# Two transformer layers: gated feed-forward, three-branch attention mixer, feed-forward, final norm

A Trainium2 kernel in raw Bass, and a series of changes to it. Each change is traced through the code, then its result is given.

Each of the `DEPTH` = 2 layers runs `ffn`, `mixer` and `ffn` in per-engine programs inside one block, and only semaphores order the engines. SP streams weight slabs into `raw`; the scalar engine writes the rounded part `whi`, and the tensor engine forms its weight products as three matmuls over high and low parts into the eight banks of `ps`. The vector engine handles residuals and most elementwise work, and Pool computes `rstd` by a power step in `norm`. At the end the vector engine writes the four parts of the final `x`, each one half of a row tile, in `LAST_ORDER`, the scalar engine squares each part into `last_ms`, `mean_square` sums a row tile into `msq`, and Pool raises it to -0.5 into `rstd`. In this tail `last_rstd` counts 1 to 4 in strict alternation of the vector engine and Pool, because the vector engine waits for 2 before it runs `mean_square(1)`.

## The inputs

The reference program's inputs, by name, type and shape:

~~~text
x: float32 [1, 256, 1024]
ffn1_norm: float32 [2, 1024]
ffn1_w_gate: float32 [2, 1024, 2816]
ffn1_w_up: float32 [2, 1024, 2816]
ffn1_w_down: float32 [2, 2816, 1024]
mix_norm: float32 [2, 1024]
w_in: float32 [2, 1024, 5852]
cmp_pos_k: float32 [2, 32, 64]
cmp_w1_k: float32 [2, 2048, 128]
cmp_w2_k: float32 [2, 128, 64]
cmp_pos_v: float32 [2, 32, 64]
cmp_w1_v: float32 [2, 2048, 128]
cmp_w2_v: float32 [2, 128, 64]
w_branch_a: float32 [2, 256, 1024]
w_branch_b: float32 [2, 256, 1024]
w_branch_c: float32 [2, 512, 1024]
w_out: float32 [2, 1024, 1024]
ffn2_norm: float32 [2, 1024]
ffn2_w_gate: float32 [2, 1024, 2816]
ffn2_w_up: float32 [2, 1024, 2816]
ffn2_w_down: float32 [2, 2816, 1024]
final_norm: float32 [1024]
~~~

## The kernel

This version passes the check below. Parts that the changes do not touch are left out, as marked.

~~~python
from contextlib import ExitStack
import numpy as np
import concourse.bass as bass
from concourse import mybir
F32 = mybir.dt.float32
F32R = mybir.dt.float32r
BF16 = mybir.dt.bfloat16
ALU = mybir.AluOpType
ACT = mybir.ActivationFunctionType
AX_X = mybir.AxisListType.X
ds = bass.ds
P = 128
SEQ, D, DFF, DEPTH = 256, 1024, 2816, 2
NT = SEQ // P
KD = D // P
HD = 64
EPS = 1e-6
ATT_SCALE = HD ** -0.5
IDX_SCALE = (4 * HD) ** -0.5
TOPK = SEQ // 4
NCMP, CMP_STRIDE, CMP_BLOCK = 15, 16, 32
CPAD = 16
BIG = 1e30
FILL = -3.0e38
TAKEN = -3.4e38
A_Q, A_K, A_V, I_Q, I_K, I_W = 0, 256, 320, 384, 640, 704
B_Q, B_K, B_V, C_Q = 708, 964, 1220, 1476
C_KC, C_VC, C_KS, C_VS, C_KW, C_VW, C_G, M_G = 1988, 2116, 2244, 2372, 2500, 2628, 2756, 2780
NPROJ = M_G
LASTU = NPROJ - 5 * 512
SLAB = 2048
FSTEP = 256
NSTEP = DFF // FSTEP
FFN_SLABS = 3 * NSTEP
MIX_SLABS = 33
LAYER_SLABS = 2 * FFN_SLABS + MIX_SLABS
M_LAST = ((10, 0, 3), (11, 3, 3), (12, 6, 2))
M_BR, M_WO = 25, 29
QBLK = {"A": 0, "I": 2, "B": 4, "R": 6}
KBLK = {"A": 0, "I": 1, "B": 2, "S": 4, "W": 6}
NQB, NKB, NRB = 10, 8, 18
ROPE = {
# ... lines 43 to 49 left out
FILLS = [((0, 1), ("qs", 0), ("qs", 1)), ((2, 3), ("k", 0), ("q", 2)), ((4, 5), ("q", 3), ("k", 1)),
# ... lines 51 to 53 left out
NFILL = len(FILLS) + 2
T1 = 5
SCORE_ORDER = [(1, 0), (0, 1), (3, 0), (2, 1), (1, 1), (0, 0), (3, 1), (2, 0)]
PAIRS = ["I", "C", "B", "S0", "W0", "S1", "W1", "A"]
ENDS = ["B", "W0", "W1", "A"]
SLOTS = [0, 1, 2, 3, 4, 5, 6, None, 7, None]
def pair_at(e):
    return SLOTS[e] if 0 <= e < len(SLOTS) else None
LAST_ORDER = [0, 2, 1, 3]
V_STEPS = 220
SETUP_WARM, SETUP_G = 1, 18
def build(nc, x_in, ffn1_w_gate, ffn1_w_up, ffn1_w_down, w_in, cmp_w1_k, cmp_w2_k, cmp_w1_v, cmp_w2_v,
# ... lines 66 to 68 left out
    with ctx:
        def sb(name, shape, dt=F32):
            return ctx.enter_context(nc.sbuf_tensor(name, shape, dt))
        def sem(name):
            return ctx.enter_context(nc.semaphore(name))
# ... lines 74 to 106 left out
        rtmp = prob[:, 0, 0:NT * 8 * HD].rearrange("p (t h c) -> p t h c", t=NT, h=8)
        xg = gr[:, D:3 * D].rearrange("p (m c) -> p m c", m=4)
        last_ms = sb("last_ms", [P, 2 * NT])
        warm = sb("warm", [P, 1])
# ... lines 111 to 123 left out
        mhalf = sb("mhalf", [P, NT])
        rstd = sb("rstd", [P, NT])
        hrstd = sb("hrstd", [P, NT])
        work = sb("work", [P, 384])
# ... lines 128 to 140 left out
        ps = ctx.enter_context(nc.psum_tensor("ps", [P, 8, 512], F32))
        def gain(l, n, k):
            c = (n % 3 * DEPTH + l + n // 3) * KD + k
            return cols[:, c:c + 1]
        def pos_c(l, v):
            c = 3 * DEPTH * KD + (v * DEPTH + l) * 16
            return cols[:, c:c + 16]
        def w2k(l):
            return w2_all[:, l, 0:2, :].rearrange("p a b -> p (a b)")
        def w2v(l):
            return w2_all[:, l, 2, :]
# ... lines 152 to 174 left out
        act_done = sem("act_done")
        at_ps = sem("at_ps")
        ath = sem("ath")
        atl = sem("atl")
        proj_done = sem("proj_done")
        fill_ps = sem("fill_ps")
        fill_a = sem("fill_a")
        v_step = sem("v_step")
        cg_done = sem("cg_done")
        cmp_ps = sem("cmp_ps")
        gelu_t = sem("gelu_t")
        gate_t = sem("gate_t")
        gate_ready = sem("gate_ready")
        sc_ps = sem("sc_ps")
        exp_done = sem("exp_done")
        exp_half = sem("exp_half")
        odd_done = sem("odd_done")
        pt_ps = sem("pt_ps")
        pt_a = sem("pt_a")
        o_ps = sem("o_ps")
        heads_hi = sem("heads_hi")
        ot_ps = sem("ot_ps")
        ot_h = sem("ot_h")
        y_ps = sem("y_ps")
        zsum = sem("zsum")
        out_done = sem("out_done")
        last_rstd = sem("last_rstd")
        xg_done = sem("xg_done")
        scaled_out = [sem(f"scaled_out{m}") for m in range(4)]
        at_step = {}
        def ends(l, f):
            return l == DEPTH - 1 and f == 1
        def first_bank(f):
            return 6 if f else 4
        def of(s):
            return s if isinstance(s, tuple) else (0, s)
        def slot(s):
            return of(s)[1] % 3
        def wait_raw(eng, l, s):
            i, c = of(s)
            eng.wait_ge(raw_in[c % 3], l * (32 * LAYER_SLABS // 3) + i * 32 + 32 * (c // 3 + 1))
        def wait_used(eng, l, s):
            i, c = of(s)
            eng.wait_ge(slab_used, l * LAYER_SLABS + i * 3 + (c + 1 + 3))
        def wait_hi(eng, l, s):
            i, c = of(s)
            eng.wait_ge(hi_done, l * LAYER_SLABS + i * 3 + c + 1)
        def wait_lo(eng, l, s):
            i, c = of(s)
            eng.wait_ge(lo_done, l * LAYER_SLABS + i * 3 + c + 1 + 3)
        def apart(eng):
            eng.sem_inc(waited, 1)
        def wait_step(eng, l, name):
            eng.wait_ge(v_step, l * V_STEPS + at_step[name])
        def score_views(t):
            if t == 0:
                return ps[:, 4, :].rearrange("p (j e c) -> p j e c", j=2, e=2)
            return ps[:, 2:4, :].rearrange("p e (j c) -> p j e c", j=2)
        def score_head(t, h):
            return score_views(t)[:, h // 2, h % 2, :]
        def prob_view(b, t):
            a, w = (0, P) if t == 0 else (512, SEQ)
            return prob[:, b, a:a + 4 * w].rearrange("p (h c) -> p h c", h=4)
        def heads_of(pair):
            if pair == "A":
                return QBLK["A"], KBLK["A"], 0, lambda h: A_V, A_Q
            if pair == "I":
                return QBLK["I"], KBLK["I"], 0, None, None
            if pair == "B":
                return QBLK["B"], KBLK["B"], 1, lambda h: B_V + h * HD, B_Q
# ... lines 245 to 247 left out
        PT_FILLS = [(0, 0), (1, 0), (1, 1)]
        def fills_before(e):
            return 0 if e <= 1 else 1 + 3 * (e - 2)
        def pt_bank(e, f):
            return 6 if f == 1 else 4 if f == 2 and e >= 6 else 5
        PT_LAYER = fills_before(len(PAIRS))
        HID_T, K_OUT, V_OUT = slice(256, 320), slice(320, 352), slice(352, 416)
        def heads_bank(n):
            return 5 if n == 3 else 7
        def heads_parts(n):
            return ((at_hi, at_lo), (bt_hi, bt_lo), (ht_hi[:, 4:6, :], ht_lo[:, 4:6, :]),
                    (ht_hi[:, 6:8, :], ht_lo[:, 6:8, :]))[n]
        def products_to(e):
            return e - 1
        def y_bank(g):
            return (g + 2) % 4
        def act_parts(i):
            if isinstance(i, int) and i == NSTEP - 1:
                return [h[:, KD - 2:KD, :].rearrange("p j c -> p (j c)") for h in (ht_hi, ht_lo)]
            return [h[:, :, :].rearrange("p j c -> p (j c)") for h in (at_hi, at_lo)]
        PT_ACT = 1 + 2 * (len(PAIRS) - 2)
        def acts_before(e):
            return 0 if e <= 1 else 1 + 2 * (e - 2)
# ... lines 271 to 299 left out
        TABLE_DMAS = 5
        def out_part(m):
            half, t = LAST_ORDER[m] // 2, LAST_ORDER[m] % 2
            return out[0, t * P:(t + 1) * P, half * 512:half * 512 + 512]
        block = ctx.enter_context(nc.Block())
        @block.vector
        def _(dve):
            count = [0]
            def step(ins, name=None):
                count[0] += 1
                ins.then_inc(v_step, 1)
                if name is not None:
                    at_step[name] = count[0]
            def own(l):
                dve.wait_ge(v_step, l * V_STEPS + count[0])
# ... lines 315 to 322 left out
            def prep(l, n, banks, blocks=range(4)):
                for k in [2 * b + j for b in blocks for j in range(2)]:
# ... lines 325 to 327 left out
                    nc.vector.scalar_tensor_tensor(ht_lo[:, k, :], src, gain(l, n, k),
                                                   ht_hi[:, k, :].bitcast(F32), ALU.mult,
                                                   ALU.subtract).then_inc(htl, 1)
            def residual(l, n, bank0, factor, last_slab, banks=None):
                for g in range(4):
                    if g == 2 and banks:
# ... lines 334 to 345 left out
            def products(l, f, i):
                r = l * 2 + f
                for t in range(NT):
# ... lines 349 to 351 left out
                    bank = t + (first_bank(f) if isinstance(i, int) and i == 0 else 0)
                    nc.vector.scalar_tensor_tensor(act[:, t, :], ps[:, bank, FSTEP:2 * FSTEP], rstd[:, t:t + 1],
                                                   sg[:, t, :], ALU.mult, ALU.mult).then_inc(act_done, 1)
            def act_rest(l, f, i):
                dve.wait_ge(ath, (l * 2 + f) * NSTEP + i + 1)
                hi, lo = act_parts(i)
                nc.vector.tensor_tensor(lo, ps[:, 2, :], hi.bitcast(F32), ALU.subtract).then_inc(atl, 1)
            def ffn(l, f):
                n, s0 = 2 * f, f * (FFN_SLABS + MIX_SLABS)
                if f == l == 0:
                    prep(l, n, (2, 3), [0, 1])
                    convert(l, s0 + 1)
                prep(l, n, (2, 3) if f == 0 else (4, 5), [2, 3])
                convert(l, s0 + 2)
                dve.wait_ge(rstd_ready, (l * 3 + n) * 3 + 3)
                products(l, f, 0)
                convert(l, s0 + 3)
                act_rest(l, f, 0)
                def one(i, end=False):
                    r, c = (0, 3 * i) if isinstance(i, int) else (i, 0)
                    convert(l, (r, s0 + c + 1))
                    convert(l, (r, s0 + c + 2))
                    products(l, f, i)
                    if isinstance(i, int):
                        act_rest(l, f, i)
                    if not end:
                        convert(l, (r, s0 + c + 3))
                    if not isinstance(i, int):
                        act_rest(l, f, i)
                with dve.Fori(1, NSTEP - 1) as i:
                    one(i)
                one(NSTEP - 1, ends(l, f))
                if not ends(l, f):
                    residual(l, n, 4, 0.5, s0 + FFN_SLABS - 1, (2, 3))
# ... lines 386 to 410 left out
            def fill_out(l, f):
                dve.wait_ge(fill_ps, l * NFILL + f + 1)
                copy_fill(lambda o, i, k: step(nc.vector.tensor_scalar(o, i, k, None, ALU.mult)), f)
                at_step["fill", f] = count[0]
            def cmp_windows(l):
# ... lines 416 to 425 left out
            def hidden_rows(l):
                dve.wait_ge(compressed_ps, l + 1)
                step(nc.vector.tensor_copy(hid_rows, ps[:, 7, 0:P]), ("hidden rows",))
            def hidden(l):
# ... lines 430 to 439 left out
                own(l)
                step(nc.vector.tensor_scalar(hid[:, 0:32], hid2[:, 0:32], 0.5, None, ALU.mult))
                for g in range(2):
                    hv = hid2[:, 32 + g * CPAD:32 + (g + 1) * CPAD].unsqueeze(1).broadcast_to([P, 4, CPAD])
                    step(nc.vector.tensor_scalar(hid_v[:, 4 * g:4 * g + 4, :], hv, 0.5, None, ALU.mult),
                         ("hidden",))
            def compressed_out(l):
# ... lines 447 to 468 left out
            def scaled(l, e, t):
# ... lines 470 to 487 left out
                for h in range(4):
                    pv = prob_view(b, t)[:, h, :]
                    rd = rden[:, b, 4 * t + h:4 * t + h + 1]
                    if pair in "AB":
                        ins = nc.vector.tensor_scalar(pv, pv, rd, None, ALU.mult)
                    else:
                        g, br = int(pair[1]), 1 if pair[0] == "S" else 2
                        ins = nc.vector.tensor_scalar(pv, pv, rd, cgt3[:, t, 4 * g + h, br:br + 1], ALU.mult, ALU.mult)
                    step(ins, ("scaled", e, t))
            def heads_rest(l, n):
                dve.wait_ge(heads_hi, l * 4 + n + 1)
                hi, lo = (v[:, :, :].rearrange("p j c -> p (j c)") for v in heads_parts(n))
                step(nc.vector.tensor_tensor(lo, ps[:, heads_bank(n), :], hi.bitcast(F32), ALU.subtract), ("heads", n))
# ... lines 501 to 544 left out
            def mixer(l):
                S = FFN_SLABS
# ... lines 547 to 574 left out
                for e in range(len(SLOTS)):
                    k, before = pair_at(e), pair_at(e - 1)
                    if e > 0 and k is not None:
                        maxima(l, k)
                    if before is not None and before >= 2:
                        dve.wait_ge(pt_ps, l * PT_LAYER + fills_before(before) + 2)
                        dve.wait_ge(o_ps, l * 6 + products_to(before - 1))
# ... lines 582 to 586 left out
                    if e == 1:
                        index_scores(l, 1)
                    if e > 0 and k is not None:
                        scaled(l, k, 0)
                    if k == len(PAIRS) - 1:
                        scaled(l, k, 1)
                    if e > 0:
                        convert(l, S + 17 + e)
                    if k is not None and 1 < k < len(PAIRS) - 1:
                        scaled(l, k, 1)
                    for _ in range(rounds[e]):
                        select_round(l, done)
                        done += 1
                assert done == 8
                heads_rest(l, 2)
                heads_rest(l, 3)
                convert(l, S + 27)
                branch_out(l, 1, 0)
                convert(l, S + 28)
                branch_out(l, 2, 1, range(0, 2))
                convert(l, S + 29)
                branch_out(l, 2, 1, range(2, 4))
                branch_out(l, 0, 2, range(0, 3))
                turned_rest(l, 0)
                turned_rest(l, 1)
                branch_out(l, 0, 2, range(3, 4))
                convert(l, S + 30)
                for n in range(2, 4):
                    turned_rest(l, n)
                for m in range(31, 34):
                    convert(l, S + m)
                residual(l, 1, 0, 1.0, S + 32, (4, 5))
            def mean_square(t):
                dve.wait_ge(ssq_done, 3 * DEPTH * NT + 2 * t + 2)
                nc.vector.scalar_tensor_tensor(msq[:, t:t + 1], last_ms[:, 2 * t:2 * t + 1], EPS,
                                               last_ms[:, 2 * t + 1:2 * t + 2], ALU.add, ALU.add)\
                    .then_inc(last_rstd, 1)
            dve.sem_inc(lo_done, 3)
            dve.wait_ge(setup_pe, 1)
            nc.vector.tensor_copy(cols[:, :], ps[:, 0, 0:112]).then_inc(setup_v, 1)
            dve.wait_ge(setup_g, SETUP_G)
            convert(0, 0)
            for l in range(DEPTH):
                count[0] = 0
                ffn(l, 0)
                mixer(l)
                ffn(l, 1)
                assert count[0] == V_STEPS, count[0]
            gf = gr[:, 0:D]
            dve.wait_ge(setup_w, 16)
            n_last = ((DEPTH - 1) * 3 + 2) * 3
            for m, g in enumerate(LAST_ORDER):
                half, t = g // 2, g % 2
                c = slice(half * 512, half * 512 + 512)
                xv = x[:, t, c]
                if m < 3:
                    dve.wait_ge(sub_out, n_last + m + 1)
                else:
                    wait_used(dve, DEPTH - 1, LAYER_SLABS - 1)
                nc.vector.scalar_tensor_tensor(xv, ps[:, 4 + g, :], 0.5, xv, ALU.mult, ALU.add).then_inc(x_new, 1)
                if m < 3:
                    dve.wait_ge(x_new, 3 * DEPTH * 4 + m + 1)
                    nc.vector.tensor_tensor(xg[:, m, :], xv, gf[:, c], ALU.mult).then_inc(xg_done, 1)
                if m == 2:
                    mean_square(0)
                    for h in range(2):
                        dve.wait_ge(last_rstd, 2)
                        nc.vector.tensor_scalar(xg[:, h, :], xg[:, h, :], rstd[:, 0:1], None, ALU.mult)\
                            .then_inc(scaled_out[h], 1)
            mean_square(1)
            dve.wait_ge(last_rstd, 4)
            nc.vector.scalar_tensor_tensor(xg[:, 3, :], x[:, 1, 512:D], rstd[:, 1:2], gf[:, 512:D], ALU.mult,
                                           ALU.mult).then_inc(scaled_out[3], 1)
        @block.gpsimd
        def _(pool):
            n = [0]
            def step(ins):
                n[0] += 1
                ins.then_inc(setup_g, 1)
            def own():
                pool.wait_ge(setup_g, n[0])
            step(nc.gpsimd.memset(mhalf[:, :], -0.5))
            assert n[0] == SETUP_WARM
            step(nc.gpsimd.memset(ident[:, :], 0.0))
            step(nc.gpsimd.memset(ident_b[:, :], 0.0))
            own()
            for m in (ident, ident_b):
                step(nc.gpsimd.affine_select(out=m[:, :], in_=m[:, :], compare_op=ALU.not_equal, fill=1.0, base=0,
                                             pattern=[[-1, P]], channel_multiplier=1))
            step(nc.gpsimd.memset(cmask[:, :, :], 0.0))
            step(nc.gpsimd.memset(cmask_b[:, :, :], 0.0))
            step(nc.gpsimd.memset(kmask_b[:, :, :], 0.0))
            step(nc.gpsimd.memset(valid[:, :], 1.0))
            step(nc.gpsimd.memset(hsel[:, :], 1.0))
            step(nc.gpsimd.memset(kc_t[:, :, :, :], 0.0))
            own()
            for m, fill in ((cmask, FILL), (cmask_b, -BIG)):
# ... lines 684 to 696 left out
            assert n[0] == SETUP_G, n[0]
            pool.wait_ge(x_loaded, 16)
            pool.sem_inc(x_new, 4)
            def norm(p):
                pool.wait_ge(ssq_done, p * NT + NT)
                apart(pool)
                nc.gpsimd.tensor_scalar(msq[:, :], ssq[:, :], 1.0 / D, EPS, ALU.mult, ALU.add).then_inc(rstd_ready, 1)
                pool.wait_ge(rstd_ready, p * 3 + 1)
                nc.gpsimd.tensor_tensor(rstd[:, :], msq[:, :], mhalf[:, :], ALU.pow).then_inc(rstd_ready, 1)
                pool.wait_ge(rstd_ready, p * 3 + 2)
                apart(pool)
                nc.gpsimd.tensor_scalar(hrstd[:, :], rstd[:, :], 0.5, None, ALU.mult).then_inc(rstd_ready, 1)
            for l in range(DEPTH):
                norm(l * 3)
                norm(l * 3 + 1)
                for w in range(6):
                    for t in range(NT):
                        pool.wait_ge(gate_t, l * 12 + 2 * w + t + 1)
                        apart(pool)
                        gv = gate[:, t, w // 2, (w % 2) * 512:(w % 2 + 1) * 512]
                        nc.gpsimd.tensor_scalar(gv, gv, 0.5, 0.5, ALU.mult, ALU.add).then_inc(gate_ready, 1)
                for g in range(4):
                    half, t = g // 2, g % 2
                    wait_step(pool, l, ("gated", 2, g))
                    a, b = (gate[:, t, br, half * 512:(half + 1) * 512] for br in (1, 2))
                    nc.gpsimd.tensor_tensor(a, a, b, ALU.add).then_inc(zsum, 1)
                norm(l * 3 + 2)
            for t in range(NT):
                pool.wait_ge(last_rstd, 2 * t + 1)
                nc.gpsimd.tensor_tensor(rstd[:, t:t + 1], msq[:, t:t + 1], mhalf[:, t:t + 1], ALU.pow)\
                    .then_inc(last_rstd, 1)
        @block.scalar
        def _(eng):
            tables = list(table_loads())
            eng.dma_start(rows[:, :], rows_dram).then_inc(rows_in, 16)
            for dst, src in tables[0:1]:
                eng.dma_start(dst, src).then_inc(tables_in, 16)
            eng.dma_start(x[:, :, :], x_in.rearrange("a (t p) d -> p (a t) d", p=P)).then_inc(x_loaded, 16)
            def convert(l, s, w=SLAB):
                wait_raw(eng, l, s)
                i, c = of(s)
                wait_used(eng, l, (i, c - 3))
                n = slot(s)
                nc.scalar.activation(whi[:, n, 0:w], raw[:, n, 0:w], ACT.Copy).then_inc(hi_done, 1)
            def squares(p):
                for t in range(NT):
                    nc.scalar.activation(p_t[:, t, :].bitcast(BF16), x[:, t, :], ACT.Square,
                                         accum_out=ssq[:, t:t + 1]).then_inc(ssq_done, 1)
            def prep(l, n, banks, blocks=range(4)):
                for k in [2 * b + j for b in blocks for j in range(2)]:
                    eng.wait_ge(xt_ps, (l * 3 + n) * 4 + k // 2 + 1)
                    src = ps[:, banks[(k // 2) % 2], (k % 2) * SEQ:(k % 2 + 1) * SEQ]
                    nc.scalar.activation(ht_hi[:, k, :], src, ACT.Copy,
                                         scale=gain(l, n, k)).then_inc(hth, 1)
                if 3 in blocks:
                    squares(l * 3 + n)
            def silu(l, f, i, first):
                r, s0 = l * 2 + f, f * (FFN_SLABS + MIX_SLABS)
                wait_used(eng, l, s0 + 1 if first else s0 + 3 * i if isinstance(i, int) else (i, s0))
                for t in range(NT):
                    if not first:
                        eng.wait_ge(act_done, r * (2 * NSTEP) + i * 2 + t - 1)
                    nc.scalar.activation(sg[:, t, :], ps[:, t + (first_bank(f) if first else 0), 0:FSTEP], ACT.Silu,
                                         scale=rstd[:, t:t + 1]).then_inc(silu_done, 1)
            def act_round(l, f, i):
                eng.wait_ge(at_ps, (l * 2 + f) * NSTEP + i + 1)
                nc.scalar.activation(act_parts(i)[0], ps[:, 2, :], ACT.Copy).then_inc(ath, 1)
            def ffn(l, f):
                n, s0 = 2 * f, f * (FFN_SLABS + MIX_SLABS)
                if f == l == 0:
                    eng.wait_ge(setup_v, 1)
                    prep(l, n, (2, 3), [0, 1])
                    convert(l, s0 + 1)
                    prep(l, n, (2, 3), [2, 3])
                else:
                    prep(l, n, (2, 3) if f == 0 else (4, 5))
                convert(l, s0 + 2)
                if f == 1:
                    warm_up()
                eng.wait_ge(rstd_ready, (l * 3 + n) * 3 + 3)
                silu(l, f, 0, True)
                convert(l, s0 + 3)
                act_round(l, f, 0)
                def one(i, end=False):
                    r, c = (0, 3 * i) if isinstance(i, int) else (i, 0)
                    convert(l, (r, s0 + c + 1))
                    convert(l, (r, s0 + c + 2))
                    silu(l, f, i, False)
                    if not end:
                        convert(l, (r, s0 + c + 3))
                    act_round(l, f, i)
                with eng.Fori(1, NSTEP - 1) as i:
                    one(i)
                one(NSTEP - 1, ends(l, f))
                if not ends(l, f):
                    convert(l, s0 + FFN_SLABS + 1)
            def project_out(l, u):
                w = 512 if u < 5 else LASTU
                wait_used(eng, l, FFN_SLABS + (2 * u + 1 if u < 5 else 12))
                for t in range(NT):
                    nc.scalar.activation(pr[:, t, u * 512:u * 512 + w], ps[:, 2 * (u % 2) + t, 0:w], ACT.Copy,
                                         scale=rstd[:, t:t + 1]).then_inc(proj_done, 1)
            def gates(l, w):
                wait_used(eng, l, FFN_SLABS + 14 + 2 * w)
                for t in range(NT):
                    nc.scalar.activation(gate[:, t, w // 2, (w % 2) * 512:(w % 2 + 1) * 512], ps[:, t, :], ACT.Tanh,
                                         scale=hrstd[:, t:t + 1]).then_inc(gate_t, 1)
            def exps(l, e, before=None):
                pair, b = PAIRS[e], e % 2
                if pair == "I":
                    eng.wait_ge(sc_ps, l * len(PAIRS) + e + 1)
                    for t in range(NT):
                        o = prob_view(b, t).rearrange("p (j e) c -> p j e c", e=2)
                        ins = nc.scalar.activation(o, score_views(t), ACT.Relu, scale=IDX_SCALE)
                    ins.then_inc(exp_done, 1)
                    return
# ... lines 813 to 819 left out
                for t in range(NT):
                    if t == 1:
                        wait_step(eng, l, ("max", e, 1))
                        if before is not None and before >= 2:
                            prob_out(l, before, 2)
                    for h in range(4):
# ... lines 826 to 829 left out
            def prob_out(l, e, f):
                eng.wait_ge(pt_ps, l * PT_LAYER + fills_before(e) + f + 1)
                if PAIRS[e] == "C":
                    nc.scalar.activation(pc_t, ps[:, pt_bank(e, f), 0:SEQ], ACT.Copy).then_inc(pt_a, 1)
                    return
                if e > 2:
                    eng.wait_ge(o_ps, l * 6 + products_to(e - 1))
                nc.scalar.activation(p_t[:, f, :], ps[:, pt_bank(e, f), :], ACT.Copy).then_inc(pt_a, 1)
            def heads_out(l, n):
                eng.wait_ge(o_ps, l * 6 + products_to(PAIRS.index(ENDS[n])))
# ... lines 840 to 842 left out
                nc.scalar.activation(hi[:, :, :].rearrange("p j c -> p (j c)"), ps[:, heads_bank(n), :],
                                     ACT.Copy).then_inc(heads_hi, 1)
            def turned(l, n):
                k, bank = 2 * n, 4 + n
                eng.wait_ge(ot_ps, l * 4 + n + 1)
                nc.scalar.activation(ht_hi[:, k:k + 2, :].rearrange("p k c -> p (k c)"), ps[:, bank, :],
                                     ACT.Copy).then_inc(ot_h, 1)
            def mixer(l):
                S = FFN_SLABS
                prep(l, 1, (2, 3))
                last_width = {S + m: nk * LASTU for m, _, nk in M_LAST}
                for m in range(2, 14):
                    convert(l, S + m, last_width.get(S + m, SLAB))
                    if m == 3:
                        eng.wait_ge(rstd_ready, (l * 3 + 1) * 3 + 3)
                    if m % 2 and m < 12:
                        project_out(l, m // 2 - 1)
                project_out(l, 5)
                for f in range(0, NFILL, 2):
                    if f == T1 + 1:
                        convert(l, S + 14)
                        eng.wait_ge(proj_done, l * 12 + 12)
                        nc.scalar.activation(cgt[:, :, :], pr[:, :, C_G:C_G + 24], ACT.Tanh,
                                             scale=0.5).then_inc(cg_done, 1)
                    eng.wait_ge(fill_ps, l * NFILL + f + 1)
                    copy_fill(lambda o, i, k: copied.append(nc.scalar.activation(o, i, ACT.Copy, scale=k)), f)
                    copied.pop().then_inc(fill_a, 1)
                    copied.clear()
                convert(l, S + 15)
                convert(l, S + 16)
                gates(l, 0)
                exps(l, 0)
                wait_step(eng, l, ("gelu arg",))
                nc.scalar.activation(hid3[:, :], hid2[:, :], ACT.Tanh, scale=0.7978845608028654).then_inc(gelu_t, 1)
                convert(l, S + 17)
                for e in range(len(SLOTS)):
                    k, before = pair_at(e), pair_at(e - 1)
                    if e in (2, 4, 6, 8):
                        gates(l, e // 2)
                    if before:
                        prob_out(l, before, 0)
                    if e == 4:
                        heads_out(l, 0)
                    if e == 6:
                        heads_out(l, 1)
                    if e > 0:
                        convert(l, S + 17 + e)
                    if k:
                        exps(l, k, before)
                    elif before:
                        prob_out(l, before, 2)
                gates(l, 5)
                heads_out(l, 2)
                heads_out(l, 3)
                for m in range(27, 30):
                    convert(l, S + m)
                for n in range(2):
                    turned(l, n)
                convert(l, S + 30)
                for n in range(2, 4):
                    turned(l, n)
                for m in range(31, 35):
                    convert(l, S + m)
            def warm_up():
                nc.scalar.activation(warm[:, :], mhalf[:, 0:1], ACT.Silu).then_inc(warmed, 1)
            copied = []
            eng.wait_ge(setup_g, SETUP_WARM)
            warm_up()
            convert(0, 0)
            for dst, src in tables[1:]:
                eng.dma_start(dst, src).then_inc(tables_in, 16)
            for l in range(DEPTH):
                ffn(l, 0)
                mixer(l)
                ffn(l, 1)
            for m, g in enumerate(LAST_ORDER):
                half, t = g // 2, g % 2
                eng.wait_ge(x_new, 3 * DEPTH * 4 + m + 1)
                nc.scalar.activation(p_t[:, t, half * 256:(half + 1) * 256].bitcast(BF16),
                                     x[:, t, half * 512:(half + 1) * 512], ACT.Square, scale=D ** -0.5,
                                     accum_out=last_ms[:, m:m + 1]).then_inc(ssq_done, 1)
            eng.wait_ge(last_rstd, 4)
            eng.wait_ge(xg_done, 3)
            nc.scalar.activation(xg[:, 2, :], xg[:, 2, :], ACT.Copy, scale=rstd[:, 1:2]).then_inc(scaled_out[2], 1)
            eng.wait_ge(scaled_out[2], 1)
            eng.dma_start(out_part(2), xg[:, 2, :]).then_inc(out_done, 16)
        @block.tensor
        def _(pe):
            def three(o, xh, xl, wh, wl, start, stop):
                nc.tensor.matmul(o, xh, wh, start=start, stop=False)
                nc.tensor.matmul(o, xh, wl, start=False, stop=False)
                return nc.tensor.matmul(o, xl, wh, start=False, stop=stop)
            def ready(l, s):
                wait_hi(pe, l, s)
                wait_lo(pe, l, s)
            def prep(l, n, banks, blocks=range(4)):
                for b in blocks:
                    pe.wait_ge(x_new, (l * 3 + n) * 4 + 2 * (b // 2) + 2)
                    if b >= 2:
                        pe.wait_ge(htl, (l * 3 + n) * KD + 2 * (b - 1))
                    for j in range(2):
                        for t in range(NT):
                            ins = nc.tensor.transpose(ps[:, banks[b % 2], j * SEQ + t * P:j * SEQ + (t + 1) * P],
                                                      x[:, t, (2 * b + j) * P:(2 * b + j + 1) * P], ident[:, :])
                    ins.then_inc(xt_ps, 1)
            def wide(l, s, k0, nk, banks, width, kstart, kstop, first=False, n=0, halfway=None, at=2):
                ready(l, s)
                wv = whi[:, slot(s), 0:nk * width].rearrange("p (k c) -> p k c", k=nk)
                wr = wlo[:, slot(s), 0:nk * width].rearrange("p (k c) -> p k c", k=nk)
                for kk in range(nk):
# ... lines 953 to 961 left out
                ins.then_inc(slab_used, 1)
            def tall(l, s, hi, lo, k0, bank0, start, stop, signal=None, between={}, bank_of=lambda g: g,
                     order=range(4)):
                ready(l, s)
                wv = whi[:, slot(s), :].rearrange("p (j c) -> p j c", j=2)
                wr = wlo[:, slot(s), :].rearrange("p (j c) -> p j c", j=2)
                for g in order:
# ... lines 969 to 975 left out
                    if g == 3:
                        ins.then_inc(slab_used, 1)
                    elif signal is not None:
                        ins.then_inc(signal, 1)
            def gate_up(l, f, i, first=False, halfway=None):
                r, s0 = l * 2 + f, f * (FFN_SLABS + MIX_SLABS)
                if not first:
                    pe.wait_ge(act_done, r * (2 * NSTEP) + i * 2)
                for a in range(2):
                    s = s0 + a if first else s0 + 3 * i - 1 + a if isinstance(i, int) else (i, s0 - 1 + a)
                    b = first_bank(f) if first else 0
                    wide(l, s, 4 * a, 4, (b, b + 1), 512, 0, KD - 1, first, 2 * f,
                         halfway if a == 0 else None)
            def turn(l, f, i):
                r = l * 2 + f
# ... lines 991 to 996 left out
            def down(l, f, i, s, start=False, between={}, order=range(4)):
# ... lines 998 to 1000 left out
                else:
                    tall(l, s, at_hi, at_lo, 0, 4, start, False, None, between)
            def ffn(l, f):
                s0, last = f * (FFN_SLABS + MIX_SLABS), NSTEP - 1
                banks = (2, 3) if f == 0 else (4, 5)
                if f == l == 0:
                    prep(l, 0, banks, [0, 1])
                gate_up(l, f, 0, True, lambda: prep(l, 2 * f, banks, [2, 3]))
                wide(l, s0 + 2, 0, 4, (0, 1), 512, 0, KD - 1)
                turn(l, f, 0)
                wide(l, s0 + 3, 4, 4, (0, 1), 512, 0, KD - 1)
                down(l, f, 0, s0 + 4, start=True)
                turn(l, f, 1)
                with pe.Fori(2, last) as i:
                    gate_up(l, f, i)
                    down(l, f, i - 1, (i, s0 + 1))
                    turn(l, f, i)
                gate_up(l, f, last)
                down(l, f, last - 1, s0 + 3 * last + 1, between={2: lambda: turn(l, f, last)})
                if not ends(l, f):
                    n = 2 * f + 1
                    down(l, f, last, s0 + FFN_SLABS - 1, between={3: lambda: prep(l, n, (2, 3), [0])})
                    prep(l, n, (2, 3), [1])
                else:
                    down(l, f, last, s0 + FFN_SLABS - 1, order=LAST_ORDER)
            def fill(l, f):
                bank = 4 + f % 4
# ... lines 1028 to 1152 left out
            def mixer(l):
                S = FFN_SLABS
                for u in range(5):
# ... lines 1156 to 1158 left out
                    for a in range(2):
                        wide(l, S + 2 * u + a, 4 * a, 4, banks, 512, 0, KD - 1, u == 0, 1,
                             (lambda: prep(l, 1, (2, 3), [2, 3])) if u == a == 0 else None)
                pe.wait_ge(proj_done, l * 12 + 8)
                for m, k0, nk in M_LAST:
# ... lines 1164 to 1188 left out
                for e in range(len(SLOTS)):
# ... lines 1190 to 1192 left out
                    if before:
                        turn_probs(l, before, 0)
                    if k is not None:
                        scores(l, k)
                    if before and before >= 2:
# ... lines 1198 to 1203 left out
                    wide(l, S + 15 + e, 4 * (e % 2), 4, (0, 1), 512, 0, KD - 1,
                         halfway=compressed if e == 0 else None, at=3)
                    if before and before >= 2:
                        weighted(l, before)
# ... lines 1208 to 1215 left out
                for a in range(4):
# ... lines 1217 to 1219 left out
                    if a == 0:
                        tall(l, S + 29, ht_hi, ht_lo, 0, 0, True, False, None,
                             {3: lambda: wait_step(pe, l, ("gated", 0, 3))})
                    elif a < 3:
# ... lines 1224 to 1237 left out
        def _(sp):
# ... lines 1239 to 1244 left out
            def rows_cols(w, l, r0, nk, c0, n):
                v = w[ds(l, 1), ds(r0, nk * P), ds(c0, n)]
                return v.rearrange("a (k p) c -> p (a k) c", p=P)
            def slab(s, nk):
                return lambda w: raw[:, slot(s), 0:nk * w].rearrange("p (k c) -> p k c", k=nk)
            def load_gate_up(l, s, wg, wu, a, col):
                v = slab(s, 4)(512)
                load(l, s, [(v[:, :, 0:FSTEP], rows_cols(wg, l, 512 * a, 4, col, FSTEP)),
                            (v[:, :, FSTEP:], rows_cols(wu, l, 512 * a, 4, col, FSTEP))])
# ... lines 1254 to 1258 left out
            def ffn(l, f, wg, wu, wd):
                s0 = f * (FFN_SLABS + MIX_SLABS)
                for a in range(2):
                    load_gate_up(l, s0 + a, wg, wu, a, 0)
                with sp.Fori(1, NSTEP) as i:
                    for a in range(2):
                        load_gate_up(l, (i, s0 - 1 + a), wg, wu, a, i * FSTEP)
                    load_halves(l, (i, s0 + 1), wd, i * FSTEP - FSTEP, 2, 0, D)
                load_halves(l, s0 + FFN_SLABS - 1, wd, DFF - FSTEP, 2, 0, D)
                if ends(l, f):
                    sp.wait_ge(x_new, (l * 3 + 2) * 4 + 4)
                    sp.dma_start(gr[:, 0:D], final_norm.rearrange("(a d) -> a d", a=1).broadcast_to([P, D]))\
                        .then_inc(setup_w, 16)
            def mixer(l):
                S = FFN_SLABS
                for m in range(10):
                    load_halves(l, S + m, w_in, 512 * (m % 2), 4, 512 * (m // 2), 512)
                sp.wait_ge(ssq_done, (l * 3 + 1) * NT + NT)
                sp.wait_ge(slab_used, l * LAYER_SLABS + FFN_SLABS + 3)
                for v, a, w in ((0, 0, cmp_w1_k), (1, 0, cmp_w1_v), (1, 1, cmp_w1_v)):
                    sp.dma_start(w1[v][a], rows_cols(w, l, 8 * a * P, 8, 0, P)).then_inc(w1_in[v], 16)
                for m, k0, nk in M_LAST:
                    load_halves(l, S + m, w_in, k0 * P, nk, 5 * 512, LASTU)
                for m in (13, 14):
                    load_halves(l, S + m, w_in, 512 * (m - 13), 4, M_G, 512)
                for q in range(2, 12):
                    if q == 5:
                        sp.wait_ge(fill_ps, (l + 1) * NFILL)
                        sp.dma_start(w1[0][1], rows_cols(cmp_w1_k, l, 8 * P, 8, 0, P)).then_inc(w1_in[0], 16)
                    load_halves(l, S + 13 + q, w_in, 512 * (q % 2), 4, M_G + 512 * (q // 2), 512)
                for m, w, r0 in ((25, w_branch_b, 0), (26, w_branch_c, 0), (27, w_branch_c, 256),
                                 (28, w_branch_a, 0), (29, w_out, 0), (30, w_out, 256), (31, w_out, 512),
                                 (32, w_out, 768)):
                    load_halves(l, S + m, w, r0, 2, 0, D)
            for l in range(DEPTH):
                ffn(l, 0, ffn1_w_gate, ffn1_w_up, ffn1_w_down)
                mixer(l)
                ffn(l, 1, ffn2_w_gate, ffn2_w_up, ffn2_w_down)
            for m in (0, 1, 3):
                sp.wait_ge(scaled_out[m], 1)
                sp.dma_start(out_part(m), xg[:, m, :]).then_inc(out_done, 16)
            sp.wait_ge(out_done, 4 * 16)
_INS = ["x", "ffn1_w_gate", "ffn1_w_up", "ffn1_w_down", "w_in", "cmp_w1_k", "cmp_w2_k", "cmp_w1_v", "cmp_w2_v",
        "w_branch_a", "w_branch_b", "w_branch_c", "w_out", "ffn2_w_gate", "ffn2_w_up", "ffn2_w_down", "final_norm"]
_ROWS = ["ffn1_norm", "mix_norm", "ffn2_norm", "cmp_pos_k", "cmp_pos_v"]
def rope_tables():
    half = HD // 2
    inv = np.float32(10000.0) ** (-np.arange(half, dtype=np.float32) / np.float32(half))
    ang = np.arange(SEQ, dtype=np.float32)[:, None] * inv[None, :].astype(np.float32)
    c, s = np.cos(ang).astype(np.float32), np.sin(ang).astype(np.float32)
    return np.concatenate([c, c], 1), np.concatenate([-s, s], 1)
def kernel(**inputs):
    import concourse.bacc as _bacc
    from concourse.bass_utils import run_bass_kernel_spmd as _run
    nc = _bacc.Bacc("TRN2", target_bir_lowering=False, num_devices=1)
    arrays, args = {}, []
    given = [(name, np.ascontiguousarray(inputs[name])) for name in _INS]
    given.append(("rows", np.concatenate([np.asarray(inputs[name]).reshape(-1, P) for name in _ROWS])))
    given += list(zip(("cos_t", "sin_t"), rope_tables()))
    for name, a in given:
        arrays[f"in_{name}_dram"] = a
        args.append(nc.dram_tensor(f"in_{name}_dram", a.shape, mybir.dt.from_np(a.dtype), kind="ExternalInput").ap())
    args.append(nc.dram_tensor("out_0_dram", (1, SEQ, D), F32, kind="ExternalOutput").ap())
    build(nc, *args)
    r = _run(nc, [arrays], core_ids=[0])
    return r.results[0]["out_0_dram"]
~~~

## The check

Each version is built for the chip and then run in the instruction-level simulator with its race detector on. The run must end, and the outputs must be finite and agree with the reference within bounds. A version can fail by a data race (a PSUM bank conflict among them), a semaphore race, a deadlock, NaN or inf, wrong values, a read of memory that it has not written, or a refusal by the build. The simulator fills memory that was never written with NaN and refuses most reads of bytes that still belong to an earlier tile.

## Change 1, to the kernel above

~~~diff
--- before.py
+++ after.py
@@ -647,13 +647,11 @@
                 if m < 3:
                     dve.wait_ge(x_new, 3 * DEPTH * 4 + m + 1)
                     nc.vector.tensor_tensor(xg[:, m, :], xv, gf[:, c], ALU.mult).then_inc(xg_done, 1)
-                if m == 2:
+                if m == 1:
                     mean_square(0)
-                    for h in range(2):
-                        dve.wait_ge(last_rstd, 2)
-                        nc.vector.tensor_scalar(xg[:, h, :], xg[:, h, :], rstd[:, 0:1], None, ALU.mult)\
-                            .then_inc(scaled_out[h], 1)
             mean_square(1)
+            dve.wait_ge(last_rstd, 2)
+            nc.vector.tensor_scalar(xg[:, 0, :], xg[:, 0, :], rstd[:, 0:1], None, ALU.mult).then_inc(scaled_out[0], 1)
             dve.wait_ge(last_rstd, 4)
             nc.vector.scalar_tensor_tensor(xg[:, 3, :], x[:, 1, 512:D], rstd[:, 1:2], gf[:, 512:D], ALU.mult,
                                            ALU.mult).then_inc(scaled_out[3], 1)
@@ -921,9 +919,12 @@
                 nc.scalar.activation(p_t[:, t, half * 256:(half + 1) * 256].bitcast(BF16),
                                      x[:, t, half * 512:(half + 1) * 512], ACT.Square, scale=D ** -0.5,
                                      accum_out=last_ms[:, m:m + 1]).then_inc(ssq_done, 1)
-            eng.wait_ge(last_rstd, 4)
-            eng.wait_ge(xg_done, 3)
-            nc.scalar.activation(xg[:, 2, :], xg[:, 2, :], ACT.Copy, scale=rstd[:, 1:2]).then_inc(scaled_out[2], 1)
+            for m in (1, 2):
+                t = LAST_ORDER[m] % 2
+                eng.wait_ge(last_rstd, 2 * t + 2)
+                eng.wait_ge(xg_done, m + 1)
+                nc.scalar.activation(xg[:, m, :], xg[:, m, :], ACT.Copy, scale=rstd[:, t:t + 1])\
+                    .then_inc(scaled_out[m], 1)
             eng.wait_ge(scaled_out[2], 1)
             eng.dma_start(out_part(2), xg[:, 2, :]).then_inc(out_done, 16)
         @block.tensor
@@ -1294,7 +1295,7 @@
                 ffn(l, 0, ffn1_w_gate, ffn1_w_up, ffn1_w_down)
                 mixer(l)
                 ffn(l, 1, ffn2_w_gate, ffn2_w_up, ffn2_w_down)
-            for m in (0, 1, 3):
+            for m in (1, 0, 3):
                 sp.wait_ge(scaled_out[m], 1)
                 sp.dma_start(out_part(m), xg[:, m, :]).then_inc(out_done, 16)
             sp.wait_ge(out_done, 4 * 16)
~~~

The change moves `mean_square(0)` to `m == 1`, leaves the scaling of `xg[:, 0, :]` on the vector engine after `mean_square(1)`, moves that of `xg[:, 1, :]` to the scalar engine, and reorders the stores. Two things are to be checked: whether `last_rstd` at 2 implies that `rstd[:, 0:1]` is written, and whether Pool's wait for `last_rstd` at 3 implies that `msq[:, 1:2]` is written.

Four instructions add 1 to `last_rstd`: those in `mean_square(0)` and `mean_square(1)` on the vector engine, and Pool's two power steps. After `mean_square(0)` the count is 1, and the vector engine has no wait on `last_rstd` before `mean_square(1)`, which waits only for `ssq_done` at 12 + 4 = 16. The scalar engine's fourth square supplies that 16, and only then does that engine reach `eng.wait_ge(last_rstd, 2 * t + 2)` with `t` = 0. Pool's first step and `mean_square(1)` can therefore land in either order around this wait. A 2 may stand for a written `rstd[:, 0:1]` or for a written `msq[:, 1:2]`.

Pool's second increment stands behind its own wait for 3. A 3 there needs both vector increments and Pool's first, so `msq[:, 1:2]` is written and this place holds.

`dve.wait_ge(last_rstd, 2)` has the same gap, since the vector engine's own two increments make 2. It stands behind the increment in `mean_square(1)`, which already collides with the scalar engine's wait. The semaphore is raced.

Verdict: it fails with a semaphore race.

Result: the version failed with a semaphore race.

~~~text
SemaphoreRace: DVE (I-1708) increments semaphore 152:last_rstd from 2 to 3 and is not ordered after Activation (I-2873)'s wait for it >= 2, which can be met by Pool (I-1885) (incremented it to 2) and also by this update: on hardware the wait may pass after either.
~~~

## Change 2, to the kernel above

~~~diff
--- before.py
+++ after.py
@@ -647,13 +647,11 @@
                 if m < 3:
                     dve.wait_ge(x_new, 3 * DEPTH * 4 + m + 1)
                     nc.vector.tensor_tensor(xg[:, m, :], xv, gf[:, c], ALU.mult).then_inc(xg_done, 1)
-                if m == 2:
+                if m == 1:
                     mean_square(0)
-                    for h in range(2):
-                        dve.wait_ge(last_rstd, 2)
-                        nc.vector.tensor_scalar(xg[:, h, :], xg[:, h, :], rstd[:, 0:1], None, ALU.mult)\
-                            .then_inc(scaled_out[h], 1)
             mean_square(1)
+            dve.wait_ge(last_rstd, 2)
+            nc.vector.tensor_scalar(xg[:, 0, :], xg[:, 0, :], rstd[:, 0:1], None, ALU.mult).then_inc(scaled_out[0], 1)
             dve.wait_ge(last_rstd, 4)
             nc.vector.scalar_tensor_tensor(xg[:, 3, :], x[:, 1, 512:D], rstd[:, 1:2], gf[:, 512:D], ALU.mult,
                                            ALU.mult).then_inc(scaled_out[3], 1)
@@ -921,9 +919,12 @@
                 nc.scalar.activation(p_t[:, t, half * 256:(half + 1) * 256].bitcast(BF16),
                                      x[:, t, half * 512:(half + 1) * 512], ACT.Square, scale=D ** -0.5,
                                      accum_out=last_ms[:, m:m + 1]).then_inc(ssq_done, 1)
-            eng.wait_ge(last_rstd, 4)
-            eng.wait_ge(xg_done, 3)
-            nc.scalar.activation(xg[:, 2, :], xg[:, 2, :], ACT.Copy, scale=rstd[:, 1:2]).then_inc(scaled_out[2], 1)
+            for m in (1, 2):
+                t = LAST_ORDER[m] % 2
+                eng.wait_ge(last_rstd, t + 1)
+                eng.wait_ge(xg_done, m + 1)
+                nc.scalar.activation(xg[:, m, :], xg[:, m, :], ACT.Copy, scale=rstd[:, t:t + 1])\
+                    .then_inc(scaled_out[m], 1)
             eng.wait_ge(scaled_out[2], 1)
             eng.dma_start(out_part(2), xg[:, 2, :]).then_inc(out_done, 16)
         @block.tensor
@@ -1294,7 +1295,7 @@
                 ffn(l, 0, ffn1_w_gate, ffn1_w_up, ffn1_w_down)
                 mixer(l)
                 ffn(l, 1, ffn2_w_gate, ffn2_w_up, ffn2_w_down)
-            for m in (0, 1, 3):
+            for m in (1, 0, 3):
                 sp.wait_ge(scaled_out[m], 1)
                 sp.dma_start(out_part(m), xg[:, m, :]).then_inc(out_done, 16)
             sp.wait_ge(out_done, 4 * 16)
~~~

The change calls `mean_square(0)` at `m == 1`, scales `xg[:, 0, :]` after `mean_square(1)`, and has the scalar engine scale parts 1 and 2 behind `eng.wait_ge(last_rstd, t + 1)`. Two things are to be checked: whether the vector engine's wait for `last_rstd` at 2 implies a written `rstd[:, 0:1]`, and whether the scalar engine's wait at `t + 1` implies a written `rstd[:, t:t + 1]`.

`mean_square` still ends in `.then_inc(last_rstd, 1)`, and Pool's power steps add to the same semaphore. The vector engine runs `mean_square(0)` at `m == 1` and `mean_square(1)` after the loop, with no wait on `last_rstd` between them. Its own two increments make 2, so `dve.wait_ge(last_rstd, 2)` can pass while Pool has not written `rstd[:, 0:1]`.

For `m` = 1 the scalar engine has `t = LAST_ORDER[m] % 2` = 2 % 2 = 0 and waits for `last_rstd` at 1. Pool's first step itself waits for 1, so the first increment is always the one in `mean_square(0)`, which writes `msq[:, 0:1]`. The other wait, `xg_done` at 2, counts vector-engine products only. The activation that scales `xg[:, 1, :]` then reads `rstd[:, 0:1]` with no order after Pool's `ALU.pow` write.

This read is met before the vector engine's. Both scalar waits are satisfied from `mean_square(0)` on, while the vector engine must still complete `mean_square(1)`, which needs the scalar engine's fourth square. The access to `rstd` is a data race.

Verdict: it fails with a data race.

Result: the version failed with a data race.

~~~text
RaceCondition: Single-core race (core 0)
READ(rstd) without proper synchronization with prior op WRITE(rstd) which is Pool instruction #74, but this READ is only synchronized with Pool instructions through #73.
Prior Instruction I-1885 :  PL TensorTensor wait:S[last_rstd]>=1 out=[dt.float32@rstd_set:[[2, 128], [1, 1]]] in=[dt.float32@msq_set:[[2, 128], [1, 1]], dt.float32@mhalf_set:[[2, 128], [1, 1]]] op=AluOpType.pow  update:S[last_rstd]++1
Current Instruction I-2874 : ACT Activation wait:S[xg_done]>=2 out=[dt.float32@gates_set+1536:[[6144, 128], [1, 512]]] in=[dt.float32@gates_set+1536:[[6144, 128], [1, 512]], 0, dt.float32@rstd_set:[[2, 128], [1, 1]], 0] func=ActivationFunctionType.Copy  update:S[scaled_out1]++1
~~~

## Change 3, to the kernel above

~~~diff
--- before.py
+++ after.py
@@ -198,6 +198,7 @@
         y_ps = sem("y_ps")
         zsum = sem("zsum")
         out_done = sem("out_done")
+        last_msq = sem("last_msq")
         last_rstd = sem("last_rstd")
         xg_done = sem("xg_done")
         scaled_out = [sem(f"scaled_out{m}") for m in range(4)]
@@ -620,7 +621,7 @@
                 dve.wait_ge(ssq_done, 3 * DEPTH * NT + 2 * t + 2)
                 nc.vector.scalar_tensor_tensor(msq[:, t:t + 1], last_ms[:, 2 * t:2 * t + 1], EPS,
                                                last_ms[:, 2 * t + 1:2 * t + 2], ALU.add, ALU.add)\
-                    .then_inc(last_rstd, 1)
+                    .then_inc(last_msq, 1)
             dve.sem_inc(lo_done, 3)
             dve.wait_ge(setup_pe, 1)
             nc.vector.tensor_copy(cols[:, :], ps[:, 0, 0:112]).then_inc(setup_v, 1)
@@ -647,13 +648,11 @@
                 if m < 3:
                     dve.wait_ge(x_new, 3 * DEPTH * 4 + m + 1)
                     nc.vector.tensor_tensor(xg[:, m, :], xv, gf[:, c], ALU.mult).then_inc(xg_done, 1)
-                if m == 2:
+                if m == 1:
                     mean_square(0)
-                    for h in range(2):
-                        dve.wait_ge(last_rstd, 2)
-                        nc.vector.tensor_scalar(xg[:, h, :], xg[:, h, :], rstd[:, 0:1], None, ALU.mult)\
-                            .then_inc(scaled_out[h], 1)
             mean_square(1)
+            dve.wait_ge(last_rstd, 2)
+            nc.vector.tensor_scalar(xg[:, 0, :], xg[:, 0, :], rstd[:, 0:1], None, ALU.mult).then_inc(scaled_out[0], 1)
             dve.wait_ge(last_rstd, 4)
             nc.vector.scalar_tensor_tensor(xg[:, 3, :], x[:, 1, 512:D], rstd[:, 1:2], gf[:, 512:D], ALU.mult,
                                            ALU.mult).then_inc(scaled_out[3], 1)
@@ -722,7 +721,7 @@
                     nc.gpsimd.tensor_tensor(a, a, b, ALU.add).then_inc(zsum, 1)
                 norm(l * 3 + 2)
             for t in range(NT):
-                pool.wait_ge(last_rstd, 2 * t + 1)
+                pool.wait_ge(last_msq, t + 1)
                 nc.gpsimd.tensor_tensor(rstd[:, t:t + 1], msq[:, t:t + 1], mhalf[:, t:t + 1], ALU.pow)\
                     .then_inc(last_rstd, 1)
         @block.scalar
@@ -921,9 +920,12 @@
                 nc.scalar.activation(p_t[:, t, half * 256:(half + 1) * 256].bitcast(BF16),
                                      x[:, t, half * 512:(half + 1) * 512], ACT.Square, scale=D ** -0.5,
                                      accum_out=last_ms[:, m:m + 1]).then_inc(ssq_done, 1)
-            eng.wait_ge(last_rstd, 4)
-            eng.wait_ge(xg_done, 3)
-            nc.scalar.activation(xg[:, 2, :], xg[:, 2, :], ACT.Copy, scale=rstd[:, 1:2]).then_inc(scaled_out[2], 1)
+            for m in (1, 2):
+                t = LAST_ORDER[m] % 2
+                eng.wait_ge(last_rstd, t + 1)
+                eng.wait_ge(xg_done, m + 1)
+                nc.scalar.activation(xg[:, m, :], xg[:, m, :], ACT.Copy, scale=rstd[:, t:t + 1])\
+                    .then_inc(scaled_out[m], 1)
             eng.wait_ge(scaled_out[2], 1)
             eng.dma_start(out_part(2), xg[:, 2, :]).then_inc(out_done, 16)
         @block.tensor
@@ -1294,7 +1296,7 @@
                 ffn(l, 0, ffn1_w_gate, ffn1_w_up, ffn1_w_down)
                 mixer(l)
                 ffn(l, 1, ffn2_w_gate, ffn2_w_up, ffn2_w_down)
-            for m in (0, 1, 3):
+            for m in (1, 0, 3):
                 sp.wait_ge(scaled_out[m], 1)
                 sp.dma_start(out_part(m), xg[:, m, :]).then_inc(out_done, 16)
             sp.wait_ge(out_done, 4 * 16)
~~~

The change has `mean_square` increment a new semaphore `last_msq`, which Pool awaits, leaves `last_rstd` to Pool's power step, and redistributes the final scaling between the vector and scalar engines. Two things are to be checked: whether the scalar engine's wait for `last_rstd` at `t + 1` implies a written `rstd[:, t:t + 1]`, and whether the increments of `last_rstd` reach every count the vector engine awaits.

`mean_square` now adds to `last_msq`, and Pool's loop over `range(NT)` waits for it at `t + 1`. The only line that adds to `last_rstd` is Pool's power step, which writes `rstd[:, t:t + 1]`. A count of 1 follows the write of column 0, and a count of 2 follows the write of column 1. The scalar engine's `eng.wait_ge(last_rstd, t + 1)` therefore implies the column that it reads, for `m` = 1 with `t` = 0 and for `m` = 2 with `t` = 1.

`NT` is `SEQ // P` = 2, so `last_rstd` ends at 2. `dve.wait_ge(last_rstd, 2)` is met after both power steps, and `xg[:, 0, :]` is scaled. The next line is `dve.wait_ge(last_rstd, 4)`. Pool's loop is finished by then, and no other line adds to the semaphore, so the count stays 2 short.

The instruction behind that wait is the only one that increments `scaled_out[3]`. SP stores parts 1 and 0, then waits for `scaled_out[3]` at 1 and never issues the last store. The vector engine and SP are parked for good.

Verdict: it deadlocks.

Result: the version deadlocked.

~~~text
DeadlockException: Deadlock detected!
simulate(): machine quiescent with 6 timeline(s) still parked — deadlock:
  The program has branches, so an instruction said to be still to come may never run.
  Core 0: DVE is stuck at I-1712 (TensorScalarPtr, kernel.py:657): last_rstd (Sem153) is 2 and must be >= 4. Everything found on this core that adds to it has run; PL I-1887 (TensorTensor, kernel.py:725) is the last in program order.
  Core 0: SP is stuck at I-7441 (DMACopy, kernel.py:1301): scaled_out3 (Sem158) is 0 and must be >= 1. DVE I-1712 (TensorScalarPtr, kernel.py:657) would add 1, but DVE is stuck at it.
[cut]
~~~

## Change 4, to the kernel above

~~~diff
--- before.py
+++ after.py
@@ -198,6 +198,7 @@
         y_ps = sem("y_ps")
         zsum = sem("zsum")
         out_done = sem("out_done")
+        last_msq = sem("last_msq")
         last_rstd = sem("last_rstd")
         xg_done = sem("xg_done")
         scaled_out = [sem(f"scaled_out{m}") for m in range(4)]
@@ -620,7 +621,7 @@
                 dve.wait_ge(ssq_done, 3 * DEPTH * NT + 2 * t + 2)
                 nc.vector.scalar_tensor_tensor(msq[:, t:t + 1], last_ms[:, 2 * t:2 * t + 1], EPS,
                                                last_ms[:, 2 * t + 1:2 * t + 2], ALU.add, ALU.add)\
-                    .then_inc(last_rstd, 1)
+                    .then_inc(last_msq, 1)
             dve.sem_inc(lo_done, 3)
             dve.wait_ge(setup_pe, 1)
             nc.vector.tensor_copy(cols[:, :], ps[:, 0, 0:112]).then_inc(setup_v, 1)
@@ -647,14 +648,12 @@
                 if m < 3:
                     dve.wait_ge(x_new, 3 * DEPTH * 4 + m + 1)
                     nc.vector.tensor_tensor(xg[:, m, :], xv, gf[:, c], ALU.mult).then_inc(xg_done, 1)
-                if m == 2:
+                if m == 1:
                     mean_square(0)
-                    for h in range(2):
-                        dve.wait_ge(last_rstd, 2)
-                        nc.vector.tensor_scalar(xg[:, h, :], xg[:, h, :], rstd[:, 0:1], None, ALU.mult)\
-                            .then_inc(scaled_out[h], 1)
             mean_square(1)
-            dve.wait_ge(last_rstd, 4)
+            dve.wait_ge(last_rstd, 1)
+            nc.vector.tensor_scalar(xg[:, 0, :], xg[:, 0, :], rstd[:, 0:1], None, ALU.mult).then_inc(scaled_out[0], 1)
+            dve.wait_ge(last_rstd, 2)
             nc.vector.scalar_tensor_tensor(xg[:, 3, :], x[:, 1, 512:D], rstd[:, 1:2], gf[:, 512:D], ALU.mult,
                                            ALU.mult).then_inc(scaled_out[3], 1)
         @block.gpsimd
@@ -722,7 +721,7 @@
                     nc.gpsimd.tensor_tensor(a, a, b, ALU.add).then_inc(zsum, 1)
                 norm(l * 3 + 2)
             for t in range(NT):
-                pool.wait_ge(last_rstd, 2 * t + 1)
+                pool.wait_ge(last_msq, t + 1)
                 nc.gpsimd.tensor_tensor(rstd[:, t:t + 1], msq[:, t:t + 1], mhalf[:, t:t + 1], ALU.pow)\
                     .then_inc(last_rstd, 1)
         @block.scalar
@@ -921,9 +920,12 @@
                 nc.scalar.activation(p_t[:, t, half * 256:(half + 1) * 256].bitcast(BF16),
                                      x[:, t, half * 512:(half + 1) * 512], ACT.Square, scale=D ** -0.5,
                                      accum_out=last_ms[:, m:m + 1]).then_inc(ssq_done, 1)
-            eng.wait_ge(last_rstd, 4)
-            eng.wait_ge(xg_done, 3)
-            nc.scalar.activation(xg[:, 2, :], xg[:, 2, :], ACT.Copy, scale=rstd[:, 1:2]).then_inc(scaled_out[2], 1)
+            for m in (1, 2):
+                t = LAST_ORDER[m] % 2
+                eng.wait_ge(last_rstd, t + 1)
+                eng.wait_ge(xg_done, m + 1)
+                nc.scalar.activation(xg[:, m, :], xg[:, m, :], ACT.Copy, scale=rstd[:, t:t + 1])\
+                    .then_inc(scaled_out[m], 1)
             eng.wait_ge(scaled_out[2], 1)
             eng.dma_start(out_part(2), xg[:, 2, :]).then_inc(out_done, 16)
         @block.tensor
@@ -1294,7 +1296,7 @@
                 ffn(l, 0, ffn1_w_gate, ffn1_w_up, ffn1_w_down)
                 mixer(l)
                 ffn(l, 1, ffn2_w_gate, ffn2_w_up, ffn2_w_down)
-            for m in (0, 1, 3):
+            for m in (1, 0, 3):
                 sp.wait_ge(scaled_out[m], 1)
                 sp.dma_start(out_part(m), xg[:, m, :]).then_inc(out_done, 16)
             sp.wait_ge(out_done, 4 * 16)
~~~

The change counts `mean_square` on a new semaphore `last_msq` and Pool's power step alone on `last_rstd`, renumbers the waits, and has the scalar engine scale `xg[:, 1, :]`. Two things are to be checked: whether every wait for `last_rstd` at `t + 1` implies a written `rstd[:, t:t + 1]`, and whether the vector engine's in-place scaling of `xg[:, 0, :]` is ordered after its earlier write.

`mean_square(t)` adds to `last_msq`, and only the vector engine does so, column 0 before column 1. Pool waits for `t + 1`, reads `msq[:, t:t + 1]`, writes `rstd[:, t:t + 1]` and adds 1 to `last_rstd`, which has no other producer. Counts 1 and 2 therefore each have one meaning. The scalar engine waits for 1 before `xg[:, 1, :]` and for 2 before `xg[:, 2, :]`; the vector engine waits for 1 before `xg[:, 0, :]` and for 2 before `xg[:, 3, :]`. The largest wait, 2, equals `NT`.

`xg[:, 0, :]` is written by the vector engine at `m` = 0, and the `m` = 1 instructions and `mean_square(0)` follow on the same queue. The in-place scaling waits for `last_rstd` at 1, which Pool raises only after the increment of `mean_square(0)`. The Trainium skill, under "VectorE: DVE Perf Modes", says that a semaphore or one intervening vector instruction removes the stale same-engine read; here both stand between.

`mean_square(0)` waits for `ssq_done` at 14, which needs `x_new` at 26, already raised at `m` = 1, so nothing blocks.

Verdict: it passes the check.

Result: the version passed the check.
